# A change to a kernel

A Trainium2 kernel in raw Bass. Each change is traced through the code before it is run; then its result is given, and at the end why.

## The inputs

From the reference program:

~~~python
D_MODEL = 1024
BATCH = 1
SEQ = 512
DEPTH = 2
GRID_W = 64
CTX_LEN = 256
ATTN_HEADS = 4
ATTN_HEAD_DIM = 64
ATTN_V_DIM = 2 * ATTN_HEAD_DIM
ATTN_WIDTH = ATTN_HEADS * ATTN_V_DIM
QK_WIDTH = ATTN_HEADS * 2 * ATTN_HEAD_DIM
POOL_WINDOWS = (2, 4, 8, 16)
POOL_WIDTH = D_MODEL // 4
POOL_GROUP = POOL_WIDTH // len(POOL_WINDOWS)
CONV_WIDTH = D_MODEL // 4
CONV_KERNEL = 31
CONV_PAD = CONV_KERNEL // 2
MIX_WIDTH = ATTN_WIDTH + POOL_WIDTH + CONV_WIDTH
IN_WIDTH = 2 * QK_WIDTH + ATTN_WIDTH + POOL_WIDTH + 2 * CONV_WIDTH
SPLITS = (QK_WIDTH, 2 * QK_WIDTH, 2 * QK_WIDTH + ATTN_WIDTH,
          2 * QK_WIDTH + ATTN_WIDTH + POOL_WIDTH,
          2 * QK_WIDTH + ATTN_WIDTH + POOL_WIDTH + CONV_WIDTH)
FFN_HIDDEN = ((8 * D_MODEL + 3 * 256 - 1) // (3 * 256)) * 256
ROPE_THETA = 10000.0
EPS = 1e-6
BLOCK_Q = 128
DEPTH_2 = 1
V_HEAD_DIM = 128
QK_NOPE_DIM = 128
QK_ROPE_DIM = 64
Q_LORA_RANK = 256
KV_LORA_RANK = 256
MLA_HEADS = D_MODEL // (2 * V_HEAD_DIM)
def setup_inputs(seed=0):
    out = dict(first_inputs(seed))
    for name, value in second_inputs(seed + 1).items():
        if name != "x":
            out[name + "_2"] = value
    return out
def setup_inputs(seed=0):
    import zlib
    import numpy as np
    out = dict(_drawn_inputs(seed))
    spreads = {}
    factors = {'b_mod': 3.061,
     'norm1_g': 8.0,
     'q_norm_g': 8.0,
     'k_norm_g': 8.0,
     'lambda_q1': 6.71,
     'lambda_k1': 8.0,
     'lambda_q2': 27.064,
     'lambda_k2': 2.846,
     'subln_g': 46.277,
     'pool_scale': 8.0,
     'conv_dw_b': 64.0,
     'conv_ln_g': 64.0,
     'conv_ln_b': 64.0,
     'norm2_g': 6.446,
     'ctx_2': 6.376,
     'c_ctx_2': 2.701,
     'b_mod_2': 2.929,
     'g_norm_mix_2': 4.187,
     'g_norm_ffn_2': 16.298,
     'g_q_norm_2': 24.841,
     'w_uq_2': 3.503,
     'g_kv_norm_2': 24.499,
     'lb_fwd_2': 8.0,
     'lb_bwd_2': 8.0,
     'g_hgrn_norm_2': 44.445}
    for name, (base, spread) in spreads.items():
        noise = np.random.default_rng([zlib.crc32(name.encode()), seed]).standard_normal(out[name].shape)
        drawn = base * np.exp(spread * noise) if base else spread * noise
        out[name] = __import__('jax').numpy.asarray(drawn.astype(out[name].dtype))
    for name, factor in factors.items():
        out[name] = (out[name] * factor).astype(out[name].dtype)
    return out
~~~

## The kernel

This version passes the check below. Parts that the changes do not touch are left out, as marked.

~~~python
import math
from contextlib import ExitStack
import numpy as np
import concourse.bass as bass
from concourse import mybir
F32 = mybir.dt.float32
F32R = mybir.dt.float32r
I32 = mybir.dt.int32
ALU = mybir.AluOpType
ACT = mybir.ActivationFunctionType
AXX = mybir.AxisListType.X
P = 128
# ... lines 13 to 19 left out
HEADS = 4
DH = 64
TAPS = 31
PAD = TAPS // 2
# ... lines 24 to 26 left out
POOL_LAT, POOL_CTX = WPAD, 3 * WPAD + LAT
# ... lines 28 to 36 left out
A_N1, A_N2, A_SUB, A_PS, A_DWB, A_LNG, A_LNB = 0, 16, 32, 34, 38, 42, 46
A_GM, A_GF, A_GQ, A_GKV, A_LBF, A_LBB, A_GHN, A_GFIN = 50, 58, 66, 68, 70, 78, 86, 87
A_C, A_CC, A_C2, A_CC2, A_ROWS = 95, 103, 111, 119, 127
B_DW, B_QG, B_KG = 0, 124, 126
C_ID, C_ONE, C_BLK, C_SWA, C_SWB, C_MF, C_MB, C_INVI, C_INVE, C_EPS, C_N = (
# ... lines 42 to 79 left out
PIECE = 512
# ... lines 81 to 87 left out
def program(nc, a, out, layers=3):
# ... lines 89 to 98 left out
    parts = [[(0, LAT), (LAT, CTX)] if t == TOK else [(0, LAT)] for t in tok_all]
    units = []
    for l in range(3):
        us = []
# ... lines 103 to 113 left out
    comp_base = [0, 2 * unit_base[1], 2 * unit_base[2]]
    pv_base = [0, 12, 20]
# ... lines 116 to 123 left out
    PAIR_ATT = (0, 7)
# ... lines 125 to 139 left out
    def pairs_saved(m):
        return len(mods_first) + 2 * (pair_at[m] + 1)
# ... lines 142 to 159 left out
    with ctx:
        def sb(name, shape, dt=F32, scope=ctx):
            return scope.enter_context(nc.sbuf_tensor(name, shape, dt))
        def sem(name):
            return ctx.enter_context(nc.semaphore(name))
        const = sb("const", [P, C_N])
        rot = sb("rot", [P, 2, TOK])
        col_a = sb("col_a", [P, A_ROWS])
# ... lines 168 to 179 left out
        n_root = sb("n_root", [P, 6 * TOK // P])
        small = sb("small", [P, 2, 8])
        sums = sb("sums", [P, HEADS * TOK // P])
        sums_eps = sb("sums_eps", [P, HEADS * TOK // P])
# ... lines 184 to 187 left out
        pool_wt = sb("pool_wt", [P, 2, P])
# ... lines 189 to 206 left out
            win_s = sb("win_s", [P, 2, POOL_W], F32, s)
            win_t = sb("win_t", [P, 2, POOL_W], F32, s)
            far_hi = sb("far_hi", [P, 3 * TOK + CTX], F32R, s)
        h_hi = sb("h_hi", [P, KD, TOK], F32R)
# ... lines 211 to 217 left out
        h_lo = sb("h_lo", [P, KD, TOK], F32R)
# ... lines 219 to 236 left out
            qk = sb("qk", [P, 8, TOK], F32, s)
            v_nat = sb("v_nat", [P, TOK // P, 512], F32, s)
            u_pool = sb("u_pool", [P, 2, POOL_W], F32, s)
            u_conv = sb("u_conv", [P, 2, CONV_W], F32, s)
            with ExitStack() as s2:
                conv_acc = sb("conv_acc", [P, 2, CONV_W - 2 * PAD], F32, s2)
# ... lines 243 to 289 left out
        ps = ctx.enter_context(nc.psum_tensor("ps", [P, 4096], F32))
        ident = const[:, C_ID:C_ID + P]
        ones = const[:, C_ONE:C_ONE + P]
        eps = const[:, C_EPS:C_EPS + 1]
# ... lines 294 to 301 left out
        mod_saved, mod_mul, bias_clear, att_pair = sem("mod_saved"), sem("mod_mul"), sem("bias_clear"), sem("att_pair")
# ... lines 303 to 309 left out
        p_sq, p_ss, p_std, p_inv, p_spread, p_turned, p_swap, p_rot, p_done = (
            sem("p_sq"), sem("p_ss"), sem("p_std"), sem("p_inv"), sem("p_spread"), sem("p_turned"),
            [sem("p_swap0"), sem("p_swap1")], sem("p_rot"), sem("p_done"))
        at_s, at_max, at_exp, at_a = sem("at_s"), sem("at_max"), sem("at_exp"), sem("at_a")
# ... lines 314 to 320 stand in the diff
                                                                sem("c_inv"), sem("c_spread"), sem("c_turned"))
        pw_in, pw_ps, pooled = sem("pw_in"), sem("pw_ps"), sem("pooled")
        c_acc = [sem("c_acc0"), sem("c_acc1")]
        c_sum, c_yc, c_sq, c_ss, c_std, c_yn, c_f = (sem("c_sum"), sem("c_yc"), sem("c_sq"),
                                                            sem("c_ss"), sem("c_std"), sem("c_yn"), sem("c_f"))
# ... lines 326 to 400 left out
        def _(sp):
# ... lines 402 to 537 left out
                sp.dma_start(out[0, t * P:(t + 1) * P, :], y_out[:, t, :]).then_inc(stored, 16)
# ... lines 539 to 546 stand in the diff
                                start=first and j == 0, stop=last, skip_group_check=True)
            return ins
        def turn_wide(pe, at, wide, tiles):
            for j in range(tiles):
                ins = pe.transpose(ps[:, at + P * j:at + P * j + P], wide[:, P * j:P * j + P], ident)
            return ins
        def spread(engine, to, root, tiles):
            to, root = to.rearrange("p (j f) -> p j f", f=P), root.unsqueeze(2).to_broadcast([P, tiles, P])
            if engine is nc.scalar:
                return engine.activation(to, root, ACT.Copy)
            return engine.tensor_copy(to, root)
# ... lines 558 to 566 left out
        def turn_number(l, u):
            return sum(len(turn_steps(v)) for k in range(l) for v in units[k]) + sum(len(turn_steps(v)) for v in units[l][:u])
# ... lines 569 to 620 left out
        def attention_act(act, l, output, saved=None):
# ... lines 622 to 699 left out
        def split_heads_hi(act, l, h):
            act.wait_ge(p_done, 4 * l + h + 1)
            for to, tile, a, b in hi_parts(l, h):
                act.activation(to, qk[:, tile, a:b], ACT.Copy).then_inc(s_hi, 1)
        def split_heads_lo(dve, l, h):
            n = hi_number(l, h)
            for i, (hi, tile, a, b) in enumerate(hi_parts(l, h)):
                dve.wait_ge(s_hi, n + i + 1)
                ins = dve.tensor_tensor(qk_lo[:, tile, a:b], qk[:, tile, a:b], hi.bitcast(F32), ALU.subtract)
# ... lines 709 to 715 stand in the diff
                h, q0 = v["h"], v["q"]
                if u == 0 or us[u - 1]["h"] != h:
                    pe.wait_ge(s_lo, 4 * l + h + 1)
                if u >= 2:
                    pe.wait_ge(at_exp, comp_base[l] + 2 * u - 2)
                def product(c, j, k0, k1):
                    rows = slice(DH * c, DH * c + DH)
# ... lines 723 to 765 left out
            if while_filling:
                while_filling()
                pe.wait_ge(mod_saved, pairs_saved(PAIR_ATT))
            for u in range(len(us)):
                if u + 2 < len(us):
# ... lines 771 to 779 stand in the diff
                act.wait_ge(at_max, comp_base[l] + 2 * u + 2)
                if u >= 2:
                    act.wait_ge(at_t, turn_number(l, u - 1))
                col = tok_all[l] // P * v["h"] + v["q"] // P
                for c, total in ((0, sums[:, col:col + 1]), (1, small[:, u % 2, 3:4])):
                    at = double_at(u, v, c)
                    act.activation(probs[:, u % 2, c, 0:v["nk"]], ps[:, at:at + v["nk"]], ACT.Exp,
                                   bias=small[:, u % 2, c:c + 1], accum_out=total,
                                   scale=qk_root[:, v["h"], v["q"] // P, c:c + 1]).then_inc(at_exp, 1)
            def copy_turned(u):
                j, i = pv_number(l, u), us[u]["i"]
                if i == 0 and j >= 2:
                    act.wait_ge(at_pv, j - 1)
                to = 256 * (j % 2) + P * i
                for step, (first, end) in enumerate(turn_steps(us[u])):
                    act.wait_ge(at_t, turn_number(l, u) + step + 1)
                    act.activation(probs_t[:, first:end, to:to + P],
                                   ps[:, TURN_AT + P * first:TURN_AT + P * end].rearrange("p (k q) -> p k q", q=P), ACT.Copy
                                   ).then_inc(at_copied, 1)
            def save(u):
                if us[u]["last"]:
                    act.wait_ge(at_pv, pv_number(l, u) + 1)
                    act.activation(output(us[u]), ps[:, PV2_AT:PV2_AT + 256], ACT.Copy).then_inc(at_saved, 1)
                    if u + 1 == len(us) or us[u + 1]["h"] != us[u]["h"]:
                        act.wait_ge(at_saved, pv_number(l, u) + 1)
                        saved(us[u]["h"])
            act.wait_ge(p_turned, 4 * l + 4)
            split_heads_hi(act, l, 1)
            exponentials(0)
            for u in range(len(us)):
                if u + 1 < len(us):
                    exponentials(u + 1)
                if u:
# ... lines 813 to 821 stand in the diff
            def top(u):
                v = us[u]
                dve.wait_ge(at_s, comp_base[l] + 2 * u + 2)
# ... lines 825 to 1067 left out
        def last_layer_act(act, next_hi, split_hi):
# ... lines 1069 to 1177 left out
            for t in range(TOK // P):
                act.wait_ge(l_up, 13 + t)
                act.activation(v_l[:, t, :], ps[:, 1024 * (t % 4):1024 * (t % 4) + 512], ACT.Copy).then_inc(l_taken, 1)
            attention_act(act, 2, lambda u: o_mla[:, u["h"], :])
            act.wait_ge(g_saved, HEADS)
            for h in range(HEADS):
                act.activation(mix_sq[h], hq[:, h, :], ACT.Square).then_inc(m_sq, 1)
# ... lines 1185 to 1193 stand in the diff
                act.wait_ge(m_f, h + 1)
                act.activation(h_hi[:, 4 + h, 0:LAT], mix_out[:, h % 2, :], ACT.Copy).then_inc(m_hi, 1)
        def last_layer_dve(dve, link):
# ... lines 1197 to 1292 left out
            for j in range(2):
                dve.wait_ge(l_up, 7 + j)
                dve.wait_ge(l_norm, 3)
                link(dve.tensor_tensor(l_tmp[:, 0:LAT], ps[:, Q_SWAP_AT[j]:Q_SWAP_AT[j] + LAT], rot[:, 1, 0:LAT], ALU.mult))
                link(dve.tensor_tensor(q_rope[:, j, :], q_rope[:, j, :], rot[:, 0, 0:LAT], ALU.mult))
                ins = dve.tensor_tensor(q_rope[:, j, :], q_rope[:, j, :], l_tmp[:, 0:LAT], ALU.add)
# ... lines 1299 to 1305 stand in the diff
                dve.tensor_tensor(h_lo[:, h, 0:LAT], o_mla[:, h, :], h_hi[:, h, 0:LAT].bitcast(F32), ALU.subtract
                                  ).then_inc(m_lo, 1)
            for h in range(HEADS):
                dve.wait_ge(m_turned, 8 + h + 1)
# ... lines 1310 to 1320 left out
        def _(pool):
# ... lines 1322 to 1348 left out
            def link(ins):
                steps[0] += 1
                ins.then_inc(pool_step, 1)
                pool.wait_ge(pool_step, steps[0])
            pool.memset(mod_bias[:, :, :], 0.0).then_inc(bias_clear, 1)
            pool.memset(pool_wt[:, :, :], 0.0).then_inc(pad_ready, 1)
            for l in range(layers):
# ... lines 1356 to 1394 left out
                if l < 2:
# ... lines 1396 to 1407 left out
                    for first, length in ((POOL_LAT, LAT), (POOL_CTX, CTX))[:len(parts[l])]:
                        for buf, rows in ((win_s, slice(0, 64)), (win_t, slice(64, 128))):
                            for side, at in ((0, first), (8, first + length - WPAD)):
# ... lines 1411 to 1417 stand in the diff
                    for i in range(g):
# ... lines 1419 to 1422 left out
        def _(act):
# ... lines 1424 to 1440 left out
            def norm_square(ni, m):
                T = norm_tokens(ni)
# ... lines 1443 to 1469 left out
            def norm(ni):
                T = norm_tokens(ni)
# ... lines 1472 to 1505 left out
            for l in range(layers):
                T = tok_all[l]
# ... lines 1508 to 1516 left out
                else:
# ... lines 1518 to 1535 left out
                    for b in range(10):
# ... lines 1537 to 1553 left out
                        elif b < 8:
# ... lines 1555 to 1564 left out
                            for t0, tw in pieces:
                                ins = act.activation(qk[:, 2 * j:2 * j + 2, t0:t0 + tw], both_tiles(at, t0), ACT.Copy, scale=gain)
                        else:
                            act.wait_ge(p_ss, 4 * l + 4)
# ... lines 1569 to 1578 stand in the diff
                            split_heads_hi(act, l, 0)
                            spread_root(7)
                    def head_square(h):
                        act.activation(qk[:, 4 + h, 0:T], qk[:, h, 0:T], ACT.Square).then_inc(m_sq, 1)
# ... lines 1583 to 1628 stand in the diff
                    for i in range(g):
# ... lines 1630 to 1632 left out
                        act.activation(ffn_sg[:, s, 0:T], ps[:, 2048 * s:2048 * s + T], ACT.Silu).then_inc(f_silu, 1)
# ... lines 1634 to 1648 left out
        def _(dve):
            steps = [0]
            def link(ins):
                steps[0] += 1
                ins.then_inc(dve_step, 1)
                dve.wait_ge(dve_step, steps[0])
# ... lines 1655 to 1666 left out
            def norm_add(ni, m):
                T = norm_tokens(ni)
# ... lines 1669 to 1676 left out
            def norm(ni, gain, mods_needed):
                T = norm_tokens(ni)
# ... lines 1679 to 1730 left out
            def pair_all(m):
                pair_steps(m, 0, 2 * KD if pair_both(m) else KD)
# ... lines 1733 to 1781 left out
            for l in range(layers):
                T = tok_all[l]
# ... lines 1784 to 1786 left out
                else:
# ... lines 1788 to 1827 left out
                                own_lo(LO_AFTER_TAP[t, k])
# ... lines 1829 to 1910 stand in the diff
                        pair_all(pair_in_block[n])
                    elif l == 0:
# ... lines 1913 to 1953 left out
        def _(pe):
# ... lines 1955 to 1974 left out
            def norm(ni, next_block):
                pe.wait_ge(psum_free[0], freed(next_block)) if next_block else None
                T = norm_tokens(ni)
# ... lines 1978 to 2019 left out
            def block_pair(n):
# ... lines 2021 to 2024 left out
# ... lines 2025 to 2031 stand in the diff
                early = [t[:, 0:early_floats(n)].rearrange("p (k n) -> p k n", n=width) for t in (early_hi, early_lo)]
                def weight(part, k, cols):
                    if n in early_blocks and (k + 1) * width <= EARLY:
                        return early[part][:, k, cols]
                    return (wh, wl)[part][:, k, cols]
                def step(t, at_k, k):
                    cols = slice(t * P, min(width, t * P + P))
                    m = cols.stop - cols.start
                    for j, (part, v) in enumerate(((0, hi), (0, lo), (1, hi))):
# ... lines 2041 to 2047 stand in the diff
                ks = list(enumerate(order or range(k_tiles)))
                if k_ready:
                    for at_k, k in ks:
# ... lines 2051 to 2062 stand in the diff
            def products_nat(s, width, tiles, first, between=None):
                wh, wl = views(s, KD, width)
                for t in range(tiles):
                    rows = slice(t * P, t * P + P)
# ... lines 2067 to 2096 left out
            for l in range(layers):
                T = tok_all[l]
# ... lines 2099 to 2101 left out
                else:
                    def head_sums(j):
                        pe.wait_ge(p_sq, 4 * l + j + 1)
                        if j >= 2:
                            pe.wait_ge(p_std, 4 * l + j - 1)
                        if l == 0 and j % 2:
                            pe.wait_ge(mod_saved, pairs_saved((0, 5 + j // 2)))
                        tiles = (T if j < 2 else TOK) // P
                        at = (3072, 3584)[j % 2] + 24 * (j // 2)
                        for t in range(2):
                            for k in range(tiles):
                                to = at + 2 * (tiles * t + k)
# ... lines 2114 to 2123 stand in the diff
                            ins = pe.transpose(ps[:, 3072 + P * k:3072 + P * k + P], qk_sq[:, i % 2, P * k:P * k + P], ident)
                        ins.then_inc(p_turned, 1)
                    for b in range(10):
                        n = base_in[l] + b
                        block_ready(n, n % 2, n // 2 if n >= 2 else None)
# ... lines 2129 to 2142 stand in the diff
                    for s in range(2):
                        pe.wait_ge(psum_free[s], base_out[l] // 2)
                    pe.wait_ge(p_rot, 4 * l + 4)
# ... lines 2146 to 2193 stand in the diff
                        for k in range(4):
# ... lines 2195 to 2198 left out
                for b in range(4):
                    n = base_out[l] + b
                    block_ready(n, n % 2, freed(n))
# ... lines 2202 to 2208 stand in the diff
                        n = b_up + i
                        block_ready(n, n % 2, freed(n))
                        products(n, KD, 256, parts[l], h_hi, h_lo,
# ... lines 2212 to 2252 left out
~~~

## The check

Each version is built for the chip and then run in the instruction-level simulator with its race detector on. The run must end, and the outputs must be finite and agree with the reference within bounds. A version can fail by a data race, a semaphore race, a deadlock, NaN or inf, wrong values, a read of memory that it has not written, or a refusal by the build. The simulator fills memory that was never written with NaN and refuses most reads of bytes that still belong to an earlier tile.

## Change 1, to the kernel above

~~~diff
--- before.py
+++ after.py
@@ -314,7 +314,7 @@
         at_t, at_copied, at_pv, at_saved = sem("at_t"), sem("at_copied"), sem("at_pv"), sem("at_saved")
         at_tail = sem("at_tail")
         s_hi, s_lo, m_arg = sem("s_hi"), sem("s_lo"), sem("m_arg")
-        pad_ready, pool_ready = sem("pad_ready"), sem("pool_ready")
+        pad_ready = sem("pad_ready")
         m_sq, m_ss, m_std, m_o, m_hi, m_lo = (sem("m_sq"), sem("m_ss"), sem("m_std"), sem("m_o"), sem("m_hi"),
                                               sem("m_lo"))
         m_inv, m_spread, m_turned, c_inv, c_spread, c_turned = (sem("m_inv"), sem("m_spread"), sem("m_turned"),
@@ -539,8 +539,11 @@
             sp.wait_ge(stored, 64)
         mix_f = v_nat[:, 0:3, :].rearrange("p a b -> p (a b)").rearrange("p (s t) -> p s t", t=TOK)
         c_square = v_nat[:, 3:6, :].rearrange("p a b -> p (a b)").rearrange("p (s t) -> p s t", t=TOK)
-        MIX_ORDER = [4, 5, 0, 1, 2, 3, 6, 7]
-        SUM_AT, SUM_C = 3072, 3584
+        MIX_ORDER = [6, 7, 4, 5, 0, 1, 2, 3]
+        MIX_AT = [4, 5, 6, 7, 2, 3, 0, 1]
+        SUM_AT, SUM_LAST, CONV_AT, SUM_C = 3072, 3584, 3072, 3072 + 128
+        def pool_at(t, t0):
+            return 2816 if t and t0 else 3072 if t else 2048 + t0
         def token_columns(pe, at, square, tiles, first, last):
             for j in range(tiles):
                 ins = pe.matmul(ps[:, at + j:at + j + 1], square[:, P * j:P * j + P], ones[:, 0:1],
@@ -709,7 +712,7 @@
             ins.then_inc(s_lo, 1)
         def double_at(u, v, c):
             return 1536 * (u % 2) + (TOK if v["nk"] == TOK else 512) * c
-        def double_pe(pe, l, values, while_filling):
+        def double_pe(pe, l, values, while_filling, before_last):
             us = units[l]
             def score(u):
                 v = us[u]
@@ -771,9 +774,11 @@
                     score(u + 2)
                 if u:
                     times_v(u - 1)
+                if u == len(us) - 1:
+                    before_last()
                 turn(u)
             times_v(len(us) - 1)
-        def double_act(act, l, output, saved, while_filling):
+        def double_act(act, l, output, saved, while_filling, before_last, before_save):
             us = units[l]
             def exponentials(u):
                 v = us[u]
@@ -813,9 +818,12 @@
                     save(u - 1)
                 elif while_filling:
                     while_filling()
+                if u == len(us) - 1:
+                    before_last()
                 copy_turned(u)
                 if u in (1, 3):
                     split_heads_hi(act, l, 2 + u // 2)
+            before_save()
             save(len(us) - 1)
         def double_dve(dve, l, link, background):
             us = units[l]
@@ -1185,9 +1193,9 @@
             act.wait_ge(at_saved, pv_base[2] + 4)
             for h in range(HEADS):
                 act.activation(h_hi[:, h, 0:LAT], o_mla[:, h, :], ACT.Copy).then_inc(m_hi, 1)
-            act.wait_ge(m_ss, 3)
+            act.wait_ge(m_ss, 5)
             act.activation(n_root[:, 0:16], ps[:, SUM_AT:SUM_AT + 16], ACT.Sqrt, bias=eps, scale=1.0 / P).then_inc(m_std, 1)
-            act.wait_ge(m_inv, 3)
+            act.wait_ge(m_inv, 5)
             for h in range(HEADS):
                 spread(act, mix_sq[h], n_root[:, 4 * h:4 * h + 4], 4).then_inc(m_spread, 1)
             for h in range(HEADS):
@@ -1299,7 +1307,7 @@
                 ins.then_inc(l_turned, 1)
                 dve.wait_ge(l_turned, j + 1)
             attention_dve(dve, 2, link, None)
-            dve.wait_ge(m_std, 3)
+            dve.wait_ge(m_std, 5)
             dve.reciprocal(n_root[:, 0:16], n_root[:, 0:16]).then_inc(m_inv, 1)
             for h in range(HEADS):
                 dve.wait_ge(m_hi, 16 + h + 1)
@@ -1411,7 +1419,14 @@
                                 edge = buf[rows, :, at:at + WPAD]
                                 fac = const[rows, C_INVE:C_INVE + 32].rearrange("p (t e) -> p t e", t=2)
                                 link(pool.tensor_tensor(edge, edge, fac[:, :, side:side + WPAD], ALU.mult))
-                    pool.engine_nop().then_inc(pool_ready, 1)
+                    for win, rows in ((win_s, slice(0, 64)), (win_t, slice(64, 128))):
+                        for t0, tw in parts[l]:
+                            at = POOL_CTX if t0 else POOL_LAT
+                            inner, u = win[rows, :, at:at + tw], u_pool[rows, :, at:at + tw]
+                            share = const[rows, C_INVI:C_INVI + 2].unsqueeze(2).to_broadcast([64, 2, tw])
+                            link(pool.tensor_tensor(inner, inner, share, ALU.mult))
+                            ins = pool.tensor_tensor(u, inner, u, ALU.subtract)
+                    ins.then_inc(pooled, 1)
                 for b in range(2, 4):
                     split_lo(base_out[l] + b, b % 2, KD * 256)
                 for b_up, b_down, g0, g in ffn_blocks(l):
@@ -1569,10 +1584,32 @@
                             ins = act.activation(v_nat[:, :, 256 * (b - 8):256 * (b - 7)],
                                                  ps[:, at:at + 1536].rearrange("p (t n) -> p t n", n=256), ACT.Copy)
                         ins.then_inc(psum_free[n % 2], 1)
+                        if b == 6:
+                            for t in range(2):
+                                act.wait_ge(c_yc, 2 * l + t + 1)
+                                for t0, tw in parts[l]:
+                                    at = t0 + (PAD if t0 else 0)
+                                    ins = act.activation(c_square[:, t, t0:t0 + tw], conv_acc[:, t, at:at + tw], ACT.Square)
+                                ins.then_inc(c_sq, 1)
                         if b == 7:
+                            tiles = T // P
+                            c_root = n_root[:, HEADS * tiles:(HEADS + 1) * tiles]
+                            act.wait_ge(c_ss, l + 1)
+                            act.activation(c_root, ps[:, SUM_C:SUM_C + tiles], ACT.Sqrt, bias=eps, scale=1.0 / 256
+                                           ).then_inc(c_std, 1)
+                            act.wait_ge(c_inv, l + 1)
+                            spread(act, c_square[:, 0, 0:T], c_root, tiles).then_inc(c_spread, 1)
                             roots(3)
                             spread_root(4)
                             spread_root(5)
+                            for t in range(2):
+                                act.wait_ge(c_yn, 2 * l + t + 1)
+                                k = 2 * l + t
+                                for t0, tw in parts[l]:
+                                    y = conv_acc[:, t, t0 + (PAD if t0 else 0):t0 + (PAD if t0 else 0) + tw]
+                                    ins = act.activation(y, y, ACT.Silu, bias=col_a[:, A_LNB + k:A_LNB + k + 1],
+                                                         scale=col_a[:, A_LNG + k:A_LNG + k + 1])
+                                ins.then_inc(c_f, 1)
                         if b == 8:
                             spread_root(6)
                             act.wait_ge(p_rot, 4 * l + 4)
@@ -1583,46 +1620,43 @@
                     def attention_pair():
                         act.wait_ge(att_pair, 1)
                         pair_out(lambda to, frm: act.activation(to, frm, ACT.Copy), PAIR_ATT, ATT_MOD_AT)
+                    tiles = T // P
+                    def conv_hi():
+                        act.wait_ge(pooled, l + 1)
+                        for t in range(2):
+                            for t0, tw in parts[l]:
+                                at = t0 + (PAD if t0 else 0)
+                                act.wait_ge(c_f, 2 * l + t + 1)
+                                ins = act.activation(h_hi[:, MIX_AT[6 + t], t0:t0 + tw], conv_acc[:, t, at:at + tw], ACT.Copy)
+                            ins.then_inc(m_hi, 1)
+                    def pool_hi(t):
+                        act.wait_ge(pw_ps, 2 * l + t + 1)
+                        for t0, tw in parts[l]:
+                            at = pool_at(t, t0)
+                            ins = act.activation(h_hi[:, MIX_AT[4 + t], t0:t0 + tw], ps[:, at:at + tw], ACT.Copy,
+                                                 scale=col_a[:, A_PS + 2 * l + t:A_PS + 2 * l + t + 1])
+                        ins.then_inc(m_hi, 1)
+                    def root_of_heads(first, end, number):
+                        act.wait_ge(m_arg, 2 * l + number)
+                        root = n_root[:, tiles * first:tiles * end]
+                        act.activation(root, root, ACT.Sqrt, scale=1.0 / P).then_inc(m_std, 1)
+                    def spread_head(h):
+                        spread(act, qk[:, 4 + h, 0:T], n_root[:, tiles * h:tiles * (h + 1)], tiles).then_inc(m_spread, 1)
+                    def before_save():
+                        root_of_heads(0, HEADS - 1, 1)
+                        pool_hi(0)
                     double_act(act, l, lambda u: qk[:, u["h"], u["g0"]:u["g0"] + u["gw"]], head_square,
-                               None if l else attention_pair)
-                    tiles = T // P
-                    for t in range(2):
-                        act.wait_ge(pw_ps, 2 * l + t + 1)
-                        act.activation(h_hi[:, 4 + t, 0:T], ps[:, 1024 * (t + 1):1024 * (t + 1) + T], ACT.Copy,
-                                       scale=col_a[:, A_PS + 2 * l + t:A_PS + 2 * l + t + 1]).then_inc(m_hi, 1)
-                    act.wait_ge(m_arg, l + 1)
-                    act.activation(n_root[:, 0:HEADS * tiles], n_root[:, 0:HEADS * tiles], ACT.Sqrt, scale=1.0 / P
-                                   ).then_inc(m_std, 1)
-                    for t in range(2):
-                        act.wait_ge(c_yc, 2 * l + t + 1)
-                        for t0, tw in parts[l]:
-                            at = t0 + (PAD if t0 else 0)
-                            ins = act.activation(c_square[:, t, t0:t0 + tw], conv_acc[:, t, at:at + tw], ACT.Square)
-                        ins.then_inc(c_sq, 1)
-                    act.wait_ge(m_inv, l + 1)
-                    for h in range(HEADS):
-                        spread(act, qk[:, 4 + h, 0:T], n_root[:, tiles * h:tiles * (h + 1)], tiles).then_inc(m_spread, 1)
-                    act.wait_ge(c_ss, l + 1)
-                    act.activation(n_root[:, HEADS * tiles:(HEADS + 1) * tiles], ps[:, SUM_C:SUM_C + tiles], ACT.Sqrt,
-                                   bias=eps, scale=1.0 / 256).then_inc(c_std, 1)
+                               None if l else attention_pair, conv_hi, before_save)
+                    pool_hi(1)
+                    act.wait_ge(m_inv, 2 * l + 1)
+                    for h in range(HEADS - 1):
+                        spread_head(h)
+                    root_of_heads(HEADS - 1, HEADS, 2)
+                    act.wait_ge(m_inv, 2 * l + 2)
+                    spread_head(HEADS - 1)
                     for h in range(HEADS):
                         act.wait_ge(m_o, 4 * l + h + 1)
-                        act.activation(h_hi[:, h, 0:T], mix_f[:, h % 2, 0:T], ACT.Copy).then_inc(m_hi, 1)
-                        if h == 1:
-                            act.wait_ge(c_inv, l + 1)
-                            spread(act, c_square[:, 0, 0:T], n_root[:, HEADS * tiles:(HEADS + 1) * tiles], tiles
-                                   ).then_inc(c_spread, 1)
-                    for t in range(2):
-                        act.wait_ge(c_yn, 2 * l + t + 1)
-                        k = 2 * l + t
-                        for t0, tw in parts[l]:
-                            at = t0 + (PAD if t0 else 0)
-                            ins = act.activation(mix_f[:, t, t0:t0 + tw], conv_acc[:, t, at:at + tw], ACT.Silu,
-                                                 bias=col_a[:, A_LNB + k:A_LNB + k + 1],
-                                                 scale=col_a[:, A_LNG + k:A_LNG + k + 1])
-                        ins.then_inc(c_f, 1)
-                        act.wait_ge(c_f, 2 * l + t + 1)
-                        act.activation(h_hi[:, 6 + t, 0:T], mix_f[:, t, 0:T], ACT.Copy).then_inc(m_hi, 1)
+                        act.activation(h_hi[:, MIX_AT[h], 0:T], mix_f[:, h % 2, 0:T], ACT.Copy).then_inc(m_hi, 1)
                 last_blocks(2 * l + 1, base_out[l])
                 norm(2 * l + 1)
                 for b_up, b_down, g0, g in ffn_blocks(l):
@@ -1829,82 +1863,86 @@
                     for j in range(2):
                         inverse(j)
                         rotate(j)
+                    dve.wait_ge(c_sum, l + 1)
+                    for t in range(2):
+                        for t0, tw in parts[l]:
+                            y = conv_acc[:, t, t0 + (PAD if t0 else 0):t0 + (PAD if t0 else 0) + tw]
+                            ins = dve.scalar_tensor_tensor(y, ps[:, CONV_AT + t0:CONV_AT + t0 + tw], -1.0 / 256, y,
+                                                           ALU.mult, ALU.add)
+                        ins.then_inc(c_yc, 1)
                     if l == 0:
+                        pair_all((0, 6))
                         own_lo(8)
-                        pair_all((0, 6))
                         own_lo(9)
                     for j in range(2, 4):
                         inverse(j)
                         rotate(j)
+                        if j == 2:
+                            c_root = n_root[:, HEADS * T // P:(HEADS + 1) * T // P]
+                            dve.wait_ge(c_std, l + 1)
+                            dve.reciprocal(c_root, c_root).then_inc(c_inv, 1)
+                    dve.wait_ge(c_turned, l + 1)
+                    for t in range(2):
+                        for t0, tw in parts[l]:
+                            y = conv_acc[:, t, t0 + (PAD if t0 else 0):t0 + (PAD if t0 else 0) + tw]
+                            ins = dve.tensor_tensor(y, y, ps[:, CONV_AT + t0:CONV_AT + t0 + tw], ALU.mult)
+                        ins.then_inc(c_yn, 1)
                     for i in range(4, 8):
                         finish_k(i)
                         if i == 4:
                             split_heads_lo(dve, l, 0)
                     for s in range(2):
                         dve.wait_ge(psum_free[s], base_out[l] // 2)
-                    def window_means():
-                        dve.wait_ge(pool_ready, l + 1)
-                        for t in range(2):
-                            for win, rows in ((win_s, slice(0, 64)), (win_t, slice(64, 128))):
-                                for t0, tw in parts[l]:
-                                    at = POOL_CTX if t0 else POOL_LAT
-                                    u = u_pool[rows, t, at:at + tw]
-                                    ins = dve.scalar_tensor_tensor(u, win[rows, t, at:at + tw],
-                                                                   const[rows, C_INVI + t:C_INVI + t + 1], u,
-                                                                   ALU.mult, ALU.subtract)
-                        ins.then_inc(pooled, 1)
                     def background(u):
                         if u in (0, 2, 4):
                             split_heads_lo(dve, l, 1 + u // 2)
-                        if u == len(units[l]) // 2:
-                            window_means()
                     double_dve(dve, l, link, background)
                     tiles = T // P
-                    dve.wait_ge(c_sum, l + 1)
-                    for t in range(2):
-                        for t0, tw in parts[l]:
-                            y = conv_acc[:, t, t0 + (PAD if t0 else 0):t0 + (PAD if t0 else 0) + tw]
-                            ins = dve.scalar_tensor_tensor(y, ps[:, t0:t0 + tw], -1.0 / 256, y, ALU.mult, ALU.add)
-                        ins.then_inc(c_yc, 1)
-                    root = n_root[:, 0:HEADS * tiles]
-                    dve.wait_ge(m_ss, l + 1)
-                    dve.tensor_tensor(root, sums_eps[:, 0:HEADS * tiles], ps[:, SUM_AT:SUM_AT + HEADS * tiles], ALU.add
-                                      ).then_inc(m_arg, 1)
-                    dve.wait_ge(m_std, l + 1)
-                    dve.reciprocal(root, root).then_inc(m_inv, 1)
+                    def head_args(first, end, number, at):
+                        dve.wait_ge(m_ss, 2 * l + number)
+                        cols = slice(tiles * first, tiles * end)
+                        dve.tensor_tensor(n_root[:, cols], sums_eps[:, cols], ps[:, at:at + tiles * (end - first)], ALU.add
+                                          ).then_inc(m_arg, 1)
+                    def head_inverse(first, end, number):
+                        dve.wait_ge(m_std, 2 * l + number)
+                        root = n_root[:, tiles * first:tiles * end]
+                        dve.reciprocal(root, root).then_inc(m_inv, 1)
+                    head_args(0, HEADS - 1, 1, 0)
+                    dve.wait_ge(at_t, turn_number(l, len(units[l]) - 1))
                     for t in range(2):
                         dve.wait_ge(m_hi, 8 * l + 1 + t)
-                        dve.scalar_tensor_tensor(h_lo[:, 4 + t, 0:T], ps[:, 1024 * (t + 1):1024 * (t + 1) + T],
-                                                 col_a[:, A_PS + 2 * l + t:A_PS + 2 * l + t + 1],
-                                                 h_hi[:, 4 + t, 0:T].bitcast(F32), ALU.mult, ALU.subtract).then_inc(m_lo, 1)
+                        for t0, tw in parts[l]:
+                            at = t0 + (PAD if t0 else 0)
+                            ins = dve.tensor_tensor(h_lo[:, MIX_AT[6 + t], t0:t0 + tw], conv_acc[:, t, at:at + tw],
+                                                    h_hi[:, MIX_AT[6 + t], t0:t0 + tw].bitcast(F32), ALU.subtract)
+                        ins.then_inc(m_lo, 1)
+                    head_inverse(0, HEADS - 1, 1)
+                    dve.wait_ge(at_t, turn_number(l, len(units[l])))
+                    for t in range(2):
+                        dve.wait_ge(m_hi, 8 * l + 3 + t)
+                        for t0, tw in parts[l]:
+                            at = pool_at(t, t0)
+                            ins = dve.scalar_tensor_tensor(h_lo[:, MIX_AT[4 + t], t0:t0 + tw], ps[:, at:at + tw],
+                                                           col_a[:, A_PS + 2 * l + t:A_PS + 2 * l + t + 1],
+                                                           h_hi[:, MIX_AT[4 + t], t0:t0 + tw].bitcast(F32),
+                                                           ALU.mult, ALU.subtract)
+                        ins.then_inc(m_lo, 1)
+                    head_args(HEADS - 1, HEADS, 2, SUM_LAST)
+                    head_inverse(HEADS - 1, HEADS, 2)
                     def head_low(h):
-                        dve.wait_ge(m_hi, 8 * l + 3 + h)
-                        dve.tensor_tensor(h_lo[:, h, 0:T], mix_f[:, h % 2, 0:T], h_hi[:, h, 0:T].bitcast(F32), ALU.subtract
-                                          ).then_inc(m_lo, 1)
+                        dve.wait_ge(m_hi, 8 * l + 5 + h)
+                        dve.tensor_tensor(h_lo[:, MIX_AT[h], 0:T], mix_f[:, h % 2, 0:T], h_hi[:, MIX_AT[h], 0:T].bitcast(F32),
+                                          ALU.subtract).then_inc(m_lo, 1)
                     for h in range(HEADS):
                         dve.wait_ge(m_turned, 4 * l + h + 1)
                         if h >= 2:
-                            dve.wait_ge(m_lo, 8 * l + 2 + h - 1)
-                        at = 1024 * (h % 2)
+                            dve.wait_ge(m_lo, 8 * l + 4 + h - 1)
+                        at = 2048 + 1024 * (h % 2)
                         dve.scalar_tensor_tensor(mix_f[:, h % 2, 0:T], qk[:, h, 0:T], gsub[:, l:l + 1], ps[:, at:at + T],
                                                  ALU.mult, ALU.mult).then_inc(m_o, 1)
-                        if h == 0:
-                            dve.wait_ge(c_std, l + 1)
-                            root = n_root[:, HEADS * tiles:(HEADS + 1) * tiles]
-                            dve.reciprocal(root, root).then_inc(c_inv, 1)
-                        else:
+                        if h:
                             head_low(h - 1)
                     head_low(HEADS - 1)
-                    dve.wait_ge(c_turned, l + 1)
-                    for t in range(2):
-                        for t0, tw in parts[l]:
-                            y = conv_acc[:, t, t0 + (PAD if t0 else 0):t0 + (PAD if t0 else 0) + tw]
-                            ins = dve.tensor_tensor(y, y, ps[:, 2048 + t0:2048 + t0 + tw], ALU.mult)
-                        ins.then_inc(c_yn, 1)
-                    for t in range(2):
-                        dve.wait_ge(m_hi, 8 * l + 7 + t)
-                        dve.tensor_tensor(h_lo[:, 6 + t, 0:T], mix_f[:, t, 0:T], h_hi[:, 6 + t, 0:T].bitcast(F32),
-                                          ALU.subtract).then_inc(m_lo, 1)
                 for b in range(4):
                     n = base_out[l] + b
                     if l == 0 and b == 0:
@@ -2025,7 +2063,8 @@
                 return lambda: pair_sum(pair_in_block[n], pair_columns(n))
             def views(s, k, w):
                 return [t[:, s, 0:k * w].rearrange("p (k n) -> p k n", n=w) for t in (w_hi, w_lo)]
-            def products(n, k_tiles, width, sp_, hi, lo, k_ready=None, then=None, order=None, place_at=None, ni=None):
+            def products(n, k_tiles, width, sp_, hi, lo, k_ready=None, then=None, order=None, place_at=None, ni=None,
+                         between=None, held=None):
                 s = n % 2
                 wh, wl = views(s, k_tiles, width)
                 tiles = (width + P - 1) // P
@@ -2041,7 +2080,8 @@
                         for t0, tw in sp_:
                             at = place_at(s, t, t0) if place_at else 2048 * s + 1024 * t + t0
                             shared = bool(k_ready and place_at and t and t0)
-                            ins = pe.matmul(ps[0:m, at:at + tw], weight(part, k, cols), v[:, k, t0:t0 + tw],
+                            ins = pe.matmul(ps[0:m, at:at + tw], weight(part, k, cols),
+                                            v[:, held[k] if held else k, t0:t0 + tw],
                                             start=(at_k == 0 and j == 0 and not shared),
                                             stop=(at_k == k_tiles - 1 and j == 2), skip_group_check=bool(k_ready))
                     return ins
@@ -2051,12 +2091,16 @@
                         k_ready(at_k)
                         for t in range(tiles):
                             ins = step(t, at_k, k)
+                        if between and at_k in between:
+                            between[at_k]()
                 else:
                     for t in range(tiles):
                         for at_k, k in ks:
                             ins = step(t, at_k, k)
                         if ni and t == 0:
                             ins.then_inc(gemm_tile, 1)
+                        if between and t in between:
+                            between[t]()
                 if then:
                     ins = then()
                 ins.then_inc(gemm_done, 1)
@@ -2114,10 +2158,33 @@
                                 ins = pe.matmul(ps[:, to:to + 2], qk_ring[j][:, t, P * k:P * k + P],
                                                 const[:, C_BLK:C_BLK + P:DH], start=True, stop=True)
                         ins.then_inc(p_ss, 1)
+                    def over(lhs, src, at, t0, tw, first=True, last=True):
+                        return pe.matmul(ps[:, at:at + tw], lhs, src(t0, tw), start=first, stop=last)
+                    def conv_sums():
+                        pe.wait_ge(p_std, 4 * l + 2)
+                        for t in range(2):
+                            pe.wait_ge(c_acc[t], TAPS * (l + 1))
+                        for t0, tw in parts[l]:
+                            for t in range(2):
+                                ins = over(ones, lambda t0, tw: conv_acc[:, t, t0 + (PAD if t0 else 0):
+                                                                         t0 + (PAD if t0 else 0) + tw],
+                                           CONV_AT + t0, t0, tw, t == 0, t == 1)
+                        ins.then_inc(c_sum, 1)
+                    def conv_square_sums():
+                        pe.wait_ge(c_yc, 2 * l + 2)
+                        for t in range(2):
+                            pe.wait_ge(c_sq, 2 * l + t + 1)
+                            ins = token_columns(pe, SUM_C, c_square[:, t, :], T // P, t == 0, t == 1)
+                        ins.then_inc(c_ss, 1)
+                    def conv_root_turned():
+                        pe.wait_ge(c_spread, l + 1)
+                        pe.wait_ge(p_std, 4 * l + 4)
+                        turn_wide(pe, CONV_AT, c_square[:, 0, :], T // P).then_inc(c_turned, 1)
                     def turn_root(i):
                         pe.wait_ge(p_spread, 4 * l + i - 3)
                         if i == 4:
                             pe.wait_ge(p_std, 4 * l + 4)
+                            pe.wait_ge(c_yn, 2 * l + 2)
                         else:
                             pe.wait_ge(p_done, 4 * l + i - 4)
                         for k in range(TOK // P):
@@ -2129,14 +2196,19 @@
                         kr = (lambda k: pe.wait_ge(n_h, KD * 2 * l + k + 1)) if b == 0 else None
                         if b < 8:
                             then = block_pair(n)
-                            if then and b == 7:
-                                pe.wait_ge(p_std, 2)
+                            pair = then
+                            def pair_after_conv():
+                                pe.wait_ge(c_yc, 2 * l + 2)
+                                return pair()
                             products(n, KD, in_width(l, b), spans(TOK if b >= 6 else T), h_hi, h_lo, kr,
-                                     then, None, in_at)
+                                     pair_after_conv if then and b == 7 else then, None, in_at, None,
+                                     {0: conv_sums} if b == 7 else None)
+                            if b == 7:
+                                conv_square_sums()
                             if b >= 5:
                                 head_sums(b - 5)
                         else:
-                            between = {1: lambda: head_sums(3)} if b == 8 else {
+                            between = {1: lambda: head_sums(3), 3: conv_root_turned} if b == 8 else {
                                 0: lambda: turn_root(4), 2: lambda: turn_root(5), 4: lambda: turn_root(6),
                                 5: lambda: turn_root(7)}
                             products_nat(n % 2, 256, TOK // P, 1536 * (n % 2), between)
@@ -2146,48 +2218,44 @@
                     def attention_pair():
                         pe.wait_ge(p_done, 4)
                         pair_sum(PAIR_ATT, ATT_MOD_AT).then_inc(att_pair, 1)
-                    double_pe(pe, l, lambda kt, h: v_nat[:, kt, h * P:h * P + P], None if l else attention_pair)
-                    def over(lhs, src, at, first=True, last=True):
+                    tiles, last_exp = T // P, comp_base[l] + 2 * len(units[l])
+                    def pool_product(t, t0, tw):
+                        at = POOL_CTX if t0 else POOL_LAT
+                        return over(pool_wt[:, t, :], lambda t0, tw: u_pool[:, t, at:at + tw], pool_at(t, t0), t0, tw)
+                    def head_square_sums(h, at):
+                        pe.wait_ge(m_sq, 4 * l + h + 1)
+                        return token_columns(pe, at, qk[:, 4 + h, :], tiles, True, True)
+                    def before_last_unit():
+                        pe.wait_ge(at_exp, last_exp - 2)
+                        for h in range(HEADS - 1):
+                            ins = head_square_sums(h, tiles * h)
+                        ins.then_inc(m_ss, 1)
+                        pe.wait_ge(pw_in, 64 * (l + 1))
+                        pe.wait_ge(pooled, l + 1)
+                        pe.wait_ge(at_exp, last_exp)
                         for t0, tw in parts[l]:
-                            ins = pe.matmul(ps[:, at + t0:at + t0 + tw], lhs, src(t0, tw), start=first, stop=last)
-                        return ins
-                    tiles = T // P
-                    pe.wait_ge(pw_in, 64 * (l + 1))
-                    pe.wait_ge(pooled, l + 1)
-                    for t in range(2):
-                        over(pool_wt[:, t, :],
-                             lambda t0, tw: u_pool[:, t, (POOL_CTX if t0 else POOL_LAT):(POOL_CTX if t0 else POOL_LAT) + tw],
-                             1024 * (t + 1)).then_inc(pw_ps, 1)
-                    for t in range(2):
-                        pe.wait_ge(c_acc[t], TAPS * (l + 1))
-                    for t in range(2):
-                        ins = over(ones, lambda t0, tw: conv_acc[:, t, t0 + (PAD if t0 else 0):t0 + (PAD if t0 else 0) + tw],
-                                   0, t == 0, t == 1)
-                    ins.then_inc(c_sum, 1)
-                    for h in range(HEADS):
-                        pe.wait_ge(m_sq, 4 * l + h + 1)
-                        ins = token_columns(pe, SUM_AT + tiles * h, qk[:, 4 + h, :], tiles, True, True)
-                    ins.then_inc(m_ss, 1)
-                    if l == 0:
-                        pe.wait_ge(mod_saved, pairs_saved(PAIR_ATT))
-                    for t in range(2):
-                        pe.wait_ge(c_sq, 2 * l + t + 1)
-                        ins = token_columns(pe, SUM_C, c_square[:, t, :], tiles, t == 0, t == 1)
-                    ins.then_inc(c_ss, 1)
-                    for h in range(HEADS):
-                        pe.wait_ge(m_spread, 4 * l + h + 1)
-                        if h == 0:
-                            pe.wait_ge(c_yc, 2 * l + 2)
-                        elif h == 1:
-                            pe.wait_ge(m_lo, 8 * l + 1)
-                        else:
-                            pe.wait_ge(m_o, 4 * l + h - 1)
-                        turn_wide(pe, 1024 * (h % 2), qk[:, 4 + h, :], tiles).then_inc(m_turned, 1)
-                    pe.wait_ge(c_spread, l + 1)
-                    pe.wait_ge(m_lo, 8 * l + 2)
-                    turn_wide(pe, 2048, c_square[:, 0, :], tiles).then_inc(c_turned, 1)
-                    pe.wait_ge(m_o, 4 * l + 4)
-                    pe.wait_ge(c_yn, 2 * l + 2)
+                            ins = pool_product(0, t0, tw)
+                        ins.then_inc(pw_ps, 1)
+                        if len(parts[l]) == 2:
+                            pool_product(1, *parts[l][1])
+                    double_pe(pe, l, lambda kt, h: v_nat[:, kt, h * P:h * P + P], None if l else attention_pair,
+                              before_last_unit)
+                    pool_product(1, *parts[l][0]).then_inc(pw_ps, 1)
+                    pe.wait_ge(m_arg, 2 * l + 1)
+                    def last_head_sums():
+                        pe.wait_ge(at_saved, pv_base[l + 1])
+                        head_square_sums(HEADS - 1, SUM_LAST).then_inc(m_ss, 1)
+                    def turn_heads(*heads):
+                        for h in heads:
+                            pe.wait_ge(m_spread, 4 * l + h + 1)
+                            if h < 2:
+                                pe.wait_ge(m_lo, 8 * l + 4)
+                                pe.wait_ge(m_arg, 2 * l + 2)
+                            else:
+                                pe.wait_ge(m_o, 4 * l + h - 1)
+                            turn_wide(pe, 2048 + 1024 * (h % 2), qk[:, 4 + h, :], tiles).then_inc(m_turned, 1)
+                    mix_between = {0: last_head_sums, 1: lambda: turn_heads(0, 1), 2: lambda: turn_heads(2),
+                                   3: lambda: turn_heads(3)}
                 def turn_ctx2(n, b):
                     pe.wait_ge(ctx2_landed, 16)
                     for half in range(2):
@@ -2202,7 +2270,8 @@
                     then = (lambda: turn_ctx2(n, b)) if l == 1 and layers == 3 and b < 2 else block_pair(n)
                     products(n, KD, 256, parts[l], h_hi, h_lo,
                              (lambda k: pe.wait_ge(m_lo, 8 * l + k + 1)) if b == 0 else None, then,
-                             MIX_ORDER if l < 2 else None, None, 2 * l + 1 if b == 3 else None)
+                             MIX_ORDER if l < 2 else None, None, 2 * l + 1 if b == 3 else None,
+                             mix_between if l < 2 and b == 0 else None, MIX_AT if l < 2 else None)
                 norm(2 * l + 1, base_ffn[l])
                 for b_up, b_down, g0, g in ffn_blocks(l):
                     for i in range(g):
~~~

### Trace

**Step 1. Hunks in order.**
- `pool_ready` is dropped.
- Constants: `MIX_ORDER` and `MIX_AT`; `SUM_LAST` 3584, `CONV_AT` 3072, `SUM_C` 3200; `pool_at`.
- `double_pe` and `double_act` gain hooks around the last unit.
- Last layer: counts on `m_ss`, `m_inv` and `m_std` go from 3 to 5.
- Pool engine: does the window means itself, increments `pooled`.
- ACT: conv squares move to b 6, conv root and Silu to b 7; the tail splits into `conv_hi`, `pool_hi` and two root groups.
- DVE: conv steps move among the rotations; the tail is rebuilt.
- `products` gains `between` and `held`.
- PE: conv sums, squares and turned root move to b 7 and 8; head sums, pool products and turned heads move around the last unit and out-block 0.

**Step 2. Geometry.** `TOK` is 768 and `LAT` 512, `CTX` 256. A bank holds 512 floats. `CONV_AT` covers 3072..3583 (bank 6) and 3584..3839 (bank 7). `SUM_C` is in bank 6. `pool_at(0)` gives 2048 (bank 4) and 2560 (bank 5). `pool_at(1)` gives 3072 (bank 6) and 2816, again bank 5.

**Step 3. Counts.** Per layer `m_ss`, `m_arg`, `m_std` and `m_inv` (after `m_std`) now rise by 2, so layer 2's single increment of `m_ss`, `m_std` and `m_inv` reaches 5. `m_hi` rises by conv 2, pool 2, heads 4: DVE waits `8*l+1+t`, `8*l+3+t`, `8*l+5+h`, in ACT's order. `m_lo` follows the same order, and `MIX_ORDER` 6,7,4,5,0..3 consumes it. Weight tile k multiplies slot `held[k]`: k=6 uses slot 0, which `MIX_AT[6]` names as writer's slot. The later out-blocks get the same `held`. Values agree.

**Step 4. Pool means.** The old form was win·inv − u. The new form multiplies `inner` by `share`, linked, then `ALU.subtract` with `inner` first: same value. Everything is SBUF. `pooled` rides on the last subtract; each Q7 core runs its instructions in order and works only on its own partitions, and the Trainium skill's GPSIMD page says completion needs all eight cores. Earlier subtracts have therefore landed. The `pool_ready` wait went with its increment.

**Step 5. Could b 7 hang?** `conv_sums` waits `p_std` 4l+2 inside `products(7)`. The old line `pe.wait_ge(p_std, 2)` stood before that same product, so two roots precede `gemm_done` of block 7 at layer 0. ACT's new wait on `c_yc` stands at the end of iteration 6. Whether `roots(1)` precedes it is in left-out lines, as are the inner waits of `rotate`. `c_yc` follows rotations 0 and 1. In the old code `head_sums(3)` waited for `mod_saved` of pair (0, 6), reached by DVE only after these rotations. So the rotations need nothing beyond block 8's opening. Whether one needs `gemm_done` of 7 is not printed. No cycle appears in printed lines.

**Step 6. b 7 onward.** ACT waits `c_inv`; DVE sends it after `own_lo(9)`, `inverse(2)` and `rotate(2)`. `own_lo`'s own waits are left out. Then `roots(3)`, PE's `conv_root_turned` after `c_spread` and `p_std` 4l+4, DVE `c_yn`, ACT Silu. `turn_root(4)` waits `c_yn`. Linear as printed.

**Step 7. Bank 6 around `SUM_C`.** PE increments `c_ss` and goes straight to `head_sums(2)`, writing 3096 in bank 6, while ACT reads 3200. Is the write ordered? `roots(2)` must precede `roots(3)` on ACT, and no call of `roots` stands between the `c_root` activation and `roots(3)`. It therefore comes earlier, and it consumes `head_sums(2)`'s `p_ss`. The write is finished before the read. `head_sums(3)` uses bank 7, and `conv_root_turned` waits `p_std` 4l+4. The layer-0 pair waits `c_yc` before it writes.

**Step 8. `c_square` in `v_nat[:, 3:6]`.** Squares land at b 6; PE reads them before `c_ss`; ACT overwrites half 0 after it. `v_nat` is filled at b 8 by ACT, after ACT's `c_yn` waits, which follow `c_turned`. PE has finished reading. The root columns 24..29 lie inside `n_root`'s 36.

**Step 9. The last unit.** `pv_base` gives 12 and 8 pairs, so 24 and 16 units at two per pair; the last is odd and stays within banks 3..5, the one before within 0..2. Head sums go to bank 0 after `at_exp` `last_exp - 2`. Pool products wait `last_exp`. The context product of t=1 writes bank 5 after `pw_ps`; can ACT already be reading bank 5 for t=0? `pool_hi(0)` is in `before_save`, after `copy_turned` of the last unit, which waits on `at_t` from transposes behind that product. TensorE matmuls complete in program order, so this is ordered. The product into bank 6 follows `times_v`, which consumes the copied turn.

**Step 10. h_hi and h_lo overwritten early?** `conv_hi` runs after ACT issued the last exponentials, hence after all scores. DVE likewise passed `top` of the last unit, and it adds `at_t` waits for all earlier turns, then all turns. Any overlap with score operands is closed; placement of the rest is not printed.

**Step 11. Tail cycle.** PE waits `m_arg` 2l+1, so bank 0 is read before out-block 0 writes it. At step 0 it waits `at_saved` and writes bank 7. ACT saves after `root_of_heads`, which needs only the first `m_arg`. At step 1 heads 0 and 1 go to 2048 and 3072 after `m_lo` 8l+4 and `m_arg` 2l+2, covering every reader of banks 4 to 7. Heads 2 and 3 wait `m_o`. DVE's first head needs `m_turned`, produced before step 2 needs anything from heads. No cycle. Block 1 writes banks 4..7 only after `m_lo` reaches 8.

**Step 12. Bank 5, ACT against DVE, layer 0.** After `m_hi` 3 DVE reads 2560..2815; ACT's `pool_hi(1)` reads 2816..3071. Nothing orders these two reads. The Trainium skill's PSUM page counts reads against reads as a collision when simultaneous. Before its read ACT must save 256 columns, square head 3 over 768 and read 512 more from bank 6; DVE meanwhile has one reciprocal and 768 elements. Overlap looks unlikely, and two reads of different bytes are no data race on contents.

**Step 13. Weighing.** Counts, slots and writer-reader pairs close. What stays open is the bank 5 read pair of step 12 and the left-out waits of steps 5 and 6, which could only make a deadlock. The riskiest new access is PE's bank 5 write at 2816, closed by `act.wait_ge(at_t, turn_number(l, u) + step + 1)`. A pass is forecast, with a bank conflict as the leading alternative.

Verdict before the run: it passes the check (chance of passing: 69 in 100).

### Result

The version failed with a data race.

~~~text
PsumBankConflict: PSUM bank conflict (core 0): Activation READ(ps) and the earlier DVE READ(ps) both use PSUM bank 5, partitions 0-31, and nothing orders them: the earlier instruction is DVE instruction #366 and engine Activation is only synchronized with DVE instructions through #359.
Prior Instruction I-4265 : DVE TensorScalarPtr out=[dt.float32r@h_lo_set+2048:[[6144, 128], [1, 256]]] in=[dt.float32@ps_set+2560:[[4096, 128], [1, 256]], dt.float32@col_a_set+34:[[127, 128], [1, 1]], dt.float32@h_hi_set+2048:[[6144, 128], [1, 256]]] op0=AluOpType.mult reverse0=False op1=AluOpType.subtract reverse1=False apply_transpose=False is_tensor_scalar_addr=False is_scalar_tensor_tensor=True is_tensor_tensor_scan=False negate_second_output=False  update:S[m_lo]++1
Current Instruction I-2011 : ACT Activation out=[dt.float32r@h_hi_set+2816:[[6144, 128], [1, 256]]] in=[dt.float32@ps_set+2816:[[4096, 128], [1, 256]], 0, dt.float32@col_a_set+35:[[127, 128], [1, 1]], 0] func=ActivationFunctionType.Copy  update:S[m_hi]++1
~~~

## Trying a fix

Step 12 found it: in layer 0 the DVE `scalar_tensor_tensor` #366 reads 2560..2815 and ACT's `pool_hi(1)` reads 2816..3071, both in bank 5. ACT knows DVE only through #359. ACT must wait for DVE's first pool subtraction, which is the third `m_lo` of the layer.

~~~diff
--- before.py
+++ after.py
@@ -1648,4 +1648,5 @@
                     double_act(act, l, lambda u: qk[:, u["h"], u["g0"]:u["g0"] + u["gw"]], head_square,
                                None if l else attention_pair, conv_hi, before_save)
+                    act.wait_ge(m_lo, 8 * l + 3)
                     pool_hi(1)
                     act.wait_ge(m_inv, 2 * l + 1)
~~~

The third `m_lo` needs only the conv copies, the first root group and `pool_hi(0)`, all issued before the new wait, so no cycle appears. The fourth `m_lo` follows `pool_hi(1)` through `m_hi`, so the count is unambiguous. In layer 1 the wait is harmless. The remaining risk is a second conflict later in the tail, in out-block 0 or in layers 1 and 2, which the first stop hid. Chance of passing: 80 in 100.

The patched version passed the check.

The run confirms that `act.wait_ge(m_lo, 8 * l + 3)` orders the reads; the patched version was not run on a chip. It cures the fault. The third `m_lo` also needs PE's last turns, through DVE's second `at_t` wait; ACT has already waited for those turns in `copy_turned`, so there is still no cycle. Placed before the whole of `pool_hi(1)`, it adds more order than needed: the bank 6 read at 3072 waits too, though only the context read shares bank 5. In layer 0 "DVE's first pool subtraction" is two instructions, and the increment rides on the second.

## Why change 1 failed

The message reports two reads of one bank and quadrant that nothing orders. The Trainium skill's PSUM page gives the rule: a ScalarE read and a VectorE read of one bank and quadrant collide when they overlap in time, disjoint columns included. `pw_ps` orders ACT behind PE, and DVE's `m_hi` wait orders DVE behind `pool_hi(0)`; neither orders ACT behind DVE. The old kernel put the two products at `1024 * (t + 1)`, banks 2 and 3 against banks 4 and 5. A chip would be harmed whenever the reads overlap.

The trace in hindsight. Step 12 found the exact pair and wrote "Nothing orders these two reads." It then dismissed the pair with "Overlap looks unlikely, and two reads of different bytes are no data race on contents." Both grounds fail. Relative work on two engines is not an order, and no ACT wait before that read named a later DVE increment than the first `m_arg` of the layer. The check reports a PSUM bank conflict as a data race, and the page that step 12 cited covers reads against reads.

Step 13 called the pair "open" and still forecast a pass.

Step 4's "works only on its own partitions" is loose. Cores are counted from the operand's start partition, so rows 0 to 63 and rows 64 to 127 fall to the same four cores. Its conclusion survives, because each core takes the instructions in order.

To carry over. When a change repacks PSUM so that two engines access one bank and quadrant, reads against reads and different columns included, look for a wait or a chain of waits that orders the two accesses, and treat its absence as a fault however far apart the estimated times are.
